# A change to a kernel

A Trainium2 kernel in raw Bass. Each change is traced through the code before it is run; then its result is given, and at the end why.

## The inputs

From the reference program:

~~~python
D_MODEL = 1024
BATCH = 1
SEQ = 256
DEPTH = 2
GRID_W = 64
CTX_LEN = 256
N_MIXERS = 3
N_POOL_LAYERS = len(range(0, DEPTH, N_MIXERS))
N_DIFF_LAYERS = len(range(1, DEPTH, N_MIXERS))
N_NAT_LAYERS = len(range(2, DEPTH, N_MIXERS))
D_FF = ((8 * D_MODEL // 3 + 255) // 256) * 256
N_MOD = 9
POOL_WINDOWS = (2, 4, 8, 16)
POOL_GROUPS = len(POOL_WINDOWS)
POOL_GW = D_MODEL // POOL_GROUPS
DIFF_HEADS = 8
DIFF_HD = D_MODEL // DIFF_HEADS // 2
NAT_HEADS = 16
NAT_HD = D_MODEL // NAT_HEADS
NAT_WIN_ROWS = 8
NAT_WIN_COLS = 16
ROPE_THETA = 10000.0
Q_BLOCK = 128
NORM_EPS = 1e-6
HEAD_DIM = 64
N_A_LAYERS = DEPTH // 2
N_B_LAYERS = DEPTH - N_A_LAYERS
MEM_LEN = 256
MEM_HEADS = 4
MEM_W = MEM_HEADS * HEAD_DIM
RWKV_HEADS = (D_MODEL - MEM_W) // HEAD_DIM
RWKV_W = RWKV_HEADS * HEAD_DIM
DECAY_LORA = 64
AAA_LORA = 64
GATE_LORA = 128
RWKV_SHIFT_W = 3 * RWKV_W + DECAY_LORA + AAA_LORA + GATE_LORA
A_IN_W = RWKV_SHIFT_W + MEM_W
DIL_GROUP_HEADS = 4
BLOCK = 128
def setup_inputs(seed=0):
    out = dict(first_inputs(seed))
    for name, value in second_inputs(seed + 1).items():
        if name != "x":
            out[name + "_2"] = value
    return out
def setup_inputs(seed=0):
    import zlib
    import numpy as np
    out = dict(_drawn_inputs(seed))
    spreads = {}
    factors = {'ffn_pre_norm_2': 4.526,
     'mix_norm_2': 3.098,
     'ffn_post_norm_2': 5.571,
     'mem_norm_2': 8.0,
     'mem_q_norm_2': 8.0,
     'mem_k_norm_2': 8.0,
     'a_w_up_2': 4.593,
     'a_a0_2': 3.288,
     'a_kk_scale_2': 51.008,
     'a_k_a_2': 5.88,
     'a_lnx_g_2': 26.386,
     'a_lnx_b_2': 53.551,
     'b_q_norm_2': 8.0,
     'kv_norm_2': 8.0,
     'kv_k_norm_2': 8.0,
     'rel_bias_2': 12.093}
    for name, (base, spread) in spreads.items():
        noise = np.random.default_rng([zlib.crc32(name.encode()), seed]).standard_normal(out[name].shape)
        drawn = base * np.exp(spread * noise) if base else spread * noise
        out[name] = __import__('jax').numpy.asarray(drawn.astype(out[name].dtype))
    for name, factor in factors.items():
        out[name] = (out[name] * factor).astype(out[name].dtype)
    return out
~~~

## The kernel

This version passes the check below. Parts that the changes do not touch are left out, as marked.

~~~python
import math
from contextlib import ExitStack
import numpy as np
import concourse.bass as bass
from concourse import mybir
D = 1024
KT = D // 128
NX = 256
NTOK = 512
DFF = 2816
GROUPS = DFF // 256
CHUNK = 2048
# ... lines 13 to 27 left out
def vector_columns():
# ... lines 29 to 34 left out
    at, col = {}, 0
# ... lines 36 to 40 left out
def constants():
    p = np.arange(128)
    half = p // 64
# ... lines 44 to 88 left out
    at, col, cols = {}, 0, []
# ... lines 90 to 94 left out
def pool_matrices():
    t, m = np.arange(NX), np.zeros((4, NX, NX), np.float32)
    for g, w in enumerate(POOL_WINDOWS):
        lo, hi = np.clip(t - w // 2, 0, NX - 1), np.clip(t - w // 2 + w - 1, 0, NX - 1)
# ... lines 99 to 123 left out
ADA_PLAN = ((6, 4), (8, 3), (2, 4))
# ... lines 125 to 130 left out
def ada_slots(f):
    ahead, per = ADA_PLAN[f]
    return [per + q % (ADA_SLOTS - per) for q in range(ahead)], per
def ada_fills(f, slot):
    ahead, per = ada_slots(f)
# ... lines 136 to 141 left out
FIRST = {}
TILE0 = []
DONE = []
for _kind, _i, _tiles in STREAM:
    FIRST[_kind, _i] = len(DONE)
# ... lines 147 to 157 left out
def pack(a):
    def cols(w, width=256):
# ... lines 160 to 174 left out
    for kind, i, _ in STREAM:
# ... lines 176 to 190 left out
        elif kind == "qkv":
            qkv = cols(a["diff_w_qkv"][0])
# ... lines 193 to 201 left out
    for name, col in at.items():
# ... lines 203 to 217 left out
def build(nc, W, ADA, CB, XT, MEMT, VEC, CST, PM, BT, REL, LAM, W0B, LORA, GUP, OUT, stop=None):
    f32, f32r = mybir.dt.float32, mybir.dt.float32r
    ACT, ALU, AX = mybir.ActivationFunctionType, mybir.AluOpType, mybir.AxisListType
    add, sub, mult, amax = ALU.add, ALU.subtract, ALU.mult, ALU.max
# ... lines 222 to 229 left out
    with ExitStack() as ctx:
        def sb(name, shape, dt=f32):
            return ctx.enter_context(nc.sbuf_tensor(name, shape, dt))
        def sem(name):
            return ctx.enter_context(nc.semaphore(name))
# ... lines 235 to 238 left out
        tsq = sb("tsq", [128, KT * NTOK])
        with nc.sbuf_tensor("hh", [128, KT, NTOK], f32r) as hh, nc.sbuf_tensor("hl", [128, KT, NTOK], f32r) as hl:
            pass
        with nc.sbuf_tensor("off_h", [128, SHIFT], f32), nc.sbuf_tensor("hh2", [128, KT, NTOK], f32r) as hh2, nc.sbuf_tensor("hl2", [128, KT, NTOK], f32r) as hl2:
            pass
        big = sb("big", [128, 2 * KT * NTOK + 64])
        with nc.sbuf_tensor("ah", [128, 2, NTOK], f32r) as ah, nc.sbuf_tensor("al", [128, 2, NTOK], f32r) as al:
            pass
        with nc.sbuf_tensor("off_a", [128, SHIFT], f32), nc.sbuf_tensor("ah2", [128, 2, NTOK], f32r) as ah2, nc.sbuf_tensor("al2", [128, 2, NTOK], f32r) as al2:
            pass
        hid = sb("hid", [128, 4 * NTOK + 64])
        wide, narrow = (hh, hl, ah, al), (hh2, hl2, ah2, al2)
# ... lines 251 to 258 left out
        rstd = sb("rstd", [128, NTOK])
        lamb = sb("lamb", [128, 256])
        cols = sb("cols", [128, 64])
        stay = sb("stay", [128, 20])
        ps_g = ctx.enter_context(nc.psum_tensor("ps_g", [128, 2, 512], f32))
        ps_u = ctx.enter_context(nc.psum_tensor("ps_u", [128, 2, 512], f32))
# ... lines 265 to 268 left out
        def C(name, n=128):
            return cst[:, cat[name]:cat[name] + n]
        ident, ones, blk = C("ident"), C("ones"), C("blk")
        BANK = [ps_g[:, 0, :], ps_g[:, 1, :], ps_u[:, 0, :], ps_u[:, 1, :]]
        HALVES = (slice(0, NX), slice(NX, NTOK))
        MEM_HALF = (HALVES[1], HALVES[0])
        w_here = [sem(f"w_here{s}") for s in range(SLOTS)]
        w_hi, w_lo = sem("w_hi"), sem("w_lo")
        mm_done = sem("mm_done")
        o_free = sem("o_free")
        c_in, c_late, x_in, m_in, pm_in, bt_in, rel_in, lora_in, lam_in = (sem(s) for s in (
            "c_in", "c_late", "x_in", "m_in", "pm_in", "bt_in", "rel_in", "lora_in", "lam_in"))
# ... lines 281 to 286 stand in the diff
        act_seq, dve_seq = sem("act_seq"), sem("dve_seq")
        y_hi, y_ready = sem("y_hi"), sem("y_ready")
        pl_mm, pl_copied = sem("pl_mm"), sem("pl_copied")
        lam_sum, lam_exp = sem("lam_sum"), sem("lam_exp")
        me_sq, me_sum, me_std, me_inv, me_t, me_hi, me_ready = (sem(n) for n in (
            "me_sq", "me_sum", "me_std", "me_inv", "me_t", "me_hi", "me_ready"))
        ro_mm, ro_sin, ro_done = sem("ro_mm"), sem("ro_sin"), sem("ro_done")
        sl_sq, sl_sum, sl_std, sl_inv, sl_back, sl_y = (sem(n) for n in ("sl_sq", "sl_sum", "sl_std", "sl_inv", "sl_back", "sl_y"))
        hn_sq, hn_sum, hn_std, hn_inv, hn_back, hn_done = (sem(n) for n in ("hn_sq", "hn_sum", "hn_std", "hn_inv", "hn_back", "hn_done"))
        at_s, at_m, at_e, at_p = sem("at_s"), sem("at_m"), sem("at_e"), sem("at_p")
        at_b = [sem(f"at_b{i}") for i in range(4)]
        at_t, at_c, at_o, at_y = sem("at_t"), sem("at_c"), sem("at_o"), sem("at_y")
        bi_row, bi_sb, bi_dram = sem("bi_row"), sem("bi_sb"), sem("bi_dram")
        rw = {n: sem("rw_" + n) for n in (
            "move", "shift", "lora", "z", "zb", "zs", "a_mm", "a_act", "a_free", "g_mm", "g_act", "sq", "ss", "std", "inv", "back", "kk", "bsq", "bsum", "bout", "bon",
            "cum", "dec", "feat", "tp", "tm", "lp", "lmask", "p", "pm", "t", "ti", "tt", "tit", "mv", "mvx", "tx", "txs", "rp", "rps",
            "lpm", "mp", "mpm", "tib", "gz", "gzs", "s", "ss2", "y", "y_in", "yout", "mean", "cen", "var", "vstd", "vinv", "vback", "fin")}
        q_sq = sem("q_sq")
        out_done = sem("out_done")
# ... lines 306 to 319 left out
        ROWS = [slice(row, row + 4) for row in ADA_ROWS]
# ... lines 321 to 372 left out
        bias = [cut(scr, at, 768, "p (g n) -> p g n", g=3) for at in (8192, 8960, 0, 768)]
# ... lines 374 to 410 left out
        def att_diff(g0):
            units = []
# ... lines 413 to 420 left out
        def att_mem(l):
            units = []
            for h in range(4):
                k, r = HEADS(h)
                for tt in range(2):
                    t = slice(tt * 128, (tt + 1) * 128)
                    units.append(dict(
                        scores=[((slice(0, 128), 0, slice(0, 256)), mem_q[l][r, k, t], mem_k[r, k, :])], width=256, subs=1, nb=2,
                        rows=r, v=[mem_v[:, b, h * 64:(h + 1) * 64] for b in range(2)],
                        y=y_all[r, (6 if l == 0 else 2) + k, t], bias=None))
            return units
        def att_dil():
            units = []
# ... lines 434 to 453 left out
        def qkv_bank(i):
            T = QKV_T0 + i
            return ps_o[:, T % BANKS if i < 4 else 2 + T % 2, :]
# ... lines 457 to 490 left out
        def _(pool):
# ... lines 492 to 497 left out
            def ada_load(b, slot, i=None, per=0):
                at = (b - ADA_B0) * 128
                rows = ADA[at:at + 128, :] if i is None else ADA[ds(i * (per * 128) + at, 128), :]
                pool.dma_start(ada_w[:, slot, :], rows).then_inc(ad_here[slot], 16)
            def ada_loads(f):
                (b0, _), (n, per) = ADA_RANGE[f], ADA_PLAN[f]
                ahead, _ = ada_ahead(f)
                ring = ADA_SLOTS - per
                for b, slot, _ in ahead[:ring]:
                    ada_load(b, slot)
                for s in range(per):
                    ada_load(b0 + n + s, s)
                for b, slot, _ in ahead[ring:]:
                    pool.wait_ge(ad_done, b - ring - ADA_B0 + 1)
                    ada_load(b, slot)
                with pool.Fori(0, GROUPS - 2) as i:
                    for s in range(per):
                        pool.wait_ge(ad_done, i * per + (b0 + n + s - ADA_B0 + 1))
                        ada_load(b0 + n + per + s, s, i, per)
                pool.wait_ge(ad_done, ADA_RANGE[f][1] - ADA_B0)
            ada_loads(0)
            pool.dma_start(pool_m.rearrange("p g b n -> p (g b n)"), PM).then_inc(pm_in, 16)
            ada_loads(1)
            ada_loads(2)
            pool.dma_start(cst[:, cat["cos"]:ncst], CST[:, cat["cos"]:ncst]).then_inc(c_late, 16)
            pool.wait_ge(mm_done, DONE[FIRST["qkv", 0]])
            pool.dma_start(mem_x, MEMT).then_inc(m_in, 16)
            pool.wait_ge(o_free, freed(TILE0[FIRST["ffn", 3]]))
            pool.dma_start(lora, LORA).then_inc(lora_in, 16)
            pool.dma_start(gup, GUP).then_inc(lora_in, 16)
            pool.wait_ge(mm_done, DONE[FIRST["a_in", 0] - 1])
            pool.dma_start(w0b, W0B).then_inc(lora_in, 16)
            pool.wait_ge(o_free, freed(TILE0[FIRST["ffn", 5]]))
            pool.dma_start(mem_x, MEMT).then_inc(m_in, 16)
            pool.dma_start(bt, BT).then_inc(bt_in, 16)
            pool.wait_ge(bi_sb, 3)
            pool.dma_start(bass.AP(bias_rows, 0, [[512, 4], [2048, 3], [1, 512]]), rowb.rearrange("p (g n) -> p g n", g=3)).then_inc(bi_dram, 16)
            pool.wait_ge(bi_dram, 16)
            for u, unit in enumerate(ATT[3]):
                j, tt = unit["bias"]
                if u >= NB:
                    pool.wait_ge(at_m, DIL0 + u - NB + 1)
                pool.dma_start(bias[u % NB], bass.AP(bias_rows, j * 512 + tt * 128, [[1, 128], [2048, 3], [1, 256]])).then_inc(at_b[u % NB], 16)
# ... lines 541 to 543 left out
        def _(act):
            hh, hl, ah, al = wide
            st = {"seq": 0, "k": 0, "t": 0, "h": 0, "hn": 0, "y": 0, "late": []}
            def link(ins):
                st["seq"] += 1
                ins.then_inc(act_seq, 1)
                act.wait_ge(act_seq, st["seq"])
            def split_hi(n, i=None, step=1, per=SLOTS):
# ... lines 552 to 554 left out
                act.wait_ge(w_here[n % SLOTS], off * (16 * per // SLOTS) + 16 * (n // SLOTS + 1))
                if n >= SLOTS:
                    act.wait_ge(mm_done, off * step + DONE[n - SLOTS])
                nc.scalar.activation(whi[:, n % SLOTS, :], wraw[:, n % SLOTS, :], ACT.Copy).then_inc(w_hi, 1)
            def square(src, N, ready, d):
                ready(act, d)
                nc.scalar.activation(tsq[:, d * NTOK:d * NTOK + N], src(d)[:, 0:N], ACT.Square).then_inc(nm_sq, 1)
            def norm(src, N, B, mode, ready, n, part=None, squared=False, again=False, memory=None, early=False, then=None, o=0, rows=range(KT)):
                k = st["k"]
                st["k"] += not again
                if st["h"]:
                    act.wait_ge(h_ready, st["h"])
                if not again:
                    nc.scalar.activation(cols[:, 61:62], C("eps", 1), ACT.Sqrt)
                    for d in range(0 if not squared else KT, KT):
                        square(src, N, ready, d)
                    if memory is not None or early:
                        split_hi(st["late"].pop())
# ... lines 573 to 600 stand in the diff
                    split_hi(st["late"].pop())
            def after(n):
                return lambda eng, d: eng.wait_ge(o_free, freed(TILE0[n] - KT + d + 1))
            def memory_squares(l):
                act.wait_ge(m_in, 16 * (l + 1))
                for d in range(KT):
                    nc.scalar.activation(mem_sq[d], mem_x[:, d, :], ACT.Square).then_inc(me_sq, 1)
            def memory_std(l):
                act.wait_ge(me_sum, l + 1)
                nc.scalar.activation(rstd[:, NX:NTOK], ps_u[:, 0, 0:NX], ACT.Sqrt, bias=C("eps", 1), scale=1.0 / D).then_inc(me_std, 1)
            def memory_hi(l):
                if l:
                    act.wait_ge(mm_done, DONE[FIRST["ffn", 6] - 1])
                for d in range(KT):
                    act.wait_ge(me_t, l * KT + d + 1)
                    nc.scalar.activation(hh[:, d, MEM_HALF[l]], mem_t[d], ACT.Copy).then_inc(me_hi, 1)
            def memory_out(l, q):
                n = FIRST["memkv", l]
                act.wait_ge(mm_done, DONE[n - 1] + q + 1)
                src = ps_o[:, (TILE0[n] + q) % BANKS, 0:NX]
                dst = mem_k[:, q, :] if q < 2 else mem_v[:, q - 2, :]
                nc.scalar.activation(dst, src, ACT.Copy).then_inc(o_free, 1)
            def ffn(f, N):
# ... lines 624 to 626 left out
                def silu(done, group):
                    act.wait_ge(mm_done, done)
                    if group is not None:
                        act.wait_ge(u_mul, group)
                    nc.scalar.activation(sg[:, :, 0:N], ps_g[:, :, 0:N], ACT.Silu).then_inc(g_act, 1)
                def hidden(group):
                    act.wait_ge(u_mul, group + 1)
                    nc.scalar.activation(ah[:, :, 0:N], tmp[:, :, 0:N], ACT.Copy).then_inc(a_hi, 1)
                per, step, _, _, n_down, n_last = ffn_pass(f)
                if f == 0:
                    act.wait_ge(cb_in, 16)
                    nc.scalar.activation(ada_c, ada_c, ACT.Silu).then_inc(ad_c, 1)
# ... lines 639 to 642 left out
                with act.Fori(0, GROUPS - 1) as i:
# ... lines 644 to 646 left out
                    act.wait_ge(mm_done, i * step + DONE[n_down])
# ... lines 648 to 657 left out
            def head_norm():
                st["hn"] += 1
                act.wait_ge(hn_sum, st["hn"])
                nc.scalar.activation(head_rows, BANK[3][0:16, 0:NX], ACT.Sqrt, bias=C("eps", 1)[0:16], scale=1.0 / 64).then_inc(hn_std, 1)
            def split_y(src, nt, width=NX):
                nc.scalar.activation(hh[:, 0:nt, 0:width], src, ACT.Copy).then_inc(y_hi, 1)
            def attention(a):
                U = ATT[a]
# ... lines 666 to 675 left out
                def exp(u):
                    g, unit = AT0[a] + u, U[u]
# ... lines 678 to 680 left out
                    bank = att_scores(g)
# ... lines 682 to 688 left out
            def subln_root(part):
                act.wait_ge(sl_sum, part + 1)
                nc.scalar.activation(subln_rows[part], subln_sums[part][32:40, 0:NX], ACT.Sqrt, bias=C("eps", 1)[32:40], scale=1.0 / 128).then_inc(sl_std, 1)
            def subln_hi(b):
                act.wait_ge(sl_y, b + 1)
                nc.scalar.activation(hh[:, 2 * b:2 * b + 2, 0:NX], y_all[:, 2 * b:2 * b + 2, :], ACT.Copy).then_inc(y_hi, 1)
            def recurrent_in():
                exp, copy = attention(1)
                n0 = FIRST["a_in", 0]
                for t, i in enumerate(A_IN):
                    act.wait_ge(mm_done, DONE[n0 - 1] + t + 1)
                    if i >= 20:
                        nc.scalar.activation(mem_q[0][:, t, :], in_bank(t), ACT.Copy).then_inc(o_free, 1)
# ... lines 702 to 812 left out
            nc.scalar.activation(sc[:], V("c", 0, 16), ACT.Silu).then_inc(ad_silu, 1)
            act.wait_ge(ad_silu, 1)
            nc.scalar.activation(cs[:, :, 0:2], sc[:].rearrange("p (v k) -> p k v", v=2), ACT.Copy).then_inc(ad_hi, 1)
# ... lines 816 to 823 left out
            def pool_copy(u):
                act.wait_ge(pl_mm, u + 1)
                if u >= 4:
                    act.wait_ge(mm_done, DONE[FIRST["pool", 0] - 1] + 2 * ((u - 4) // 2) + 2)
                nc.scalar.activation(pool_z[u % 4], pool_bank(u), ACT.Copy).then_inc(pl_copied, 1)
# ... lines 829 to 841 left out
            nc.scalar.activation(cols[:, 58:60], cols[:, 56:58], ACT.Exp).then_inc(lam_exp, 1)
            diff_attention()
            chunks("wo", 0, late=1)
            hh, hl, ah, al = narrow
# ... lines 846 to 851 left out
            norm(lambda d: x[:, d, :], NX, None, "split", lambda eng, d: eng.wait_ge(nm_t, t_final), FIRST["ffn", 4])
# ... lines 853 to 858 left out
            def decays(i):
# ... lines 860 to 865 left out
                nc.scalar.activation(dinv.rearrange("p (u n) -> p u n", u=2), cum[:, :, 0, :], ACT.Exp, scale=c0).then_inc(rw["dec"], 1)
            def token_major(i):
# ... lines 868 to 875 left out
                nc.scalar.activation(xs[i % 2][:, :, 0:64].rearrange("p (q u) n -> p q u n", q=2), al_, ACT.Copy).then_inc(rw["tm"], 1)
            def mv_out(i):
                act.wait_ge(rw["mv"], i + 1)
                nc.scalar.activation(xs[i % 2][:, :, 64:128], FREE[4][:, 0:256].rearrange(quarters, m=4), ACT.Copy).then_inc(rw["mvx"], 1)
            def tx_out(i):
                act.wait_ge(rw["tx"], i + 1)
                nc.scalar.activation(tx, FREE[0].rearrange(quarters, m=4), ACT.Copy).then_inc(rw["txs"], 1)
# ... lines 883 to 896 left out
            nc.scalar.activation(head_rows, BANK[3][0:16, 0:NX], ACT.Sqrt, bias=C("lnx_eps", 1)[0:16], scale=1.0 / 64).then_inc(rw["vstd"], 1)
            act.wait_ge(at_y, AT0[2])
            for b in (3, 0, 1, 2):
                if b < 3:
                    act.wait_ge(rw["fin"], b + 1)
                nc.scalar.activation(hh[:, 2 * b:2 * b + 2, 0:NX], y_all[:, 2 * b:2 * b + 2, :], ACT.Copy).then_inc(y_hi, 1)
            chunks("a_out", 0, late=1)
            norm(lambda d: x[:, d, :], NX, None, "split", after(FIRST["ffn", 5]), FIRST["ffn", 5])
            ffn(5, NX)
            memory_squares(1)
            norm(lambda d: x[:, d, :], NX, None, "split", after(FIRST["kv", 0]), FIRST["kv", 0])
            memory_std(1)
            n = FIRST["kv", 0]
            for c in range(6):
                split_hi(n + c + SLOTS)
                if c in (0, 1):
# ... lines 913 to 918 stand in the diff
            chunks("memkv", 1)
            dilated_in()
            dilated_out()
            chunks("b_out", 0, late=1)
            norm(lambda d: x[:, d, :], NX, None, "split", after(FIRST["ffn", 7]), FIRST["ffn", 7])
            ffn(7, NX)
# ... lines 925 to 931 stand in the diff
                ins.then_inc(dve_seq, 1)
                dve.wait_ge(dve_seq, st["seq"])
            def split_lo(n, i=None, per=SLOTS):
                if n >= PADDED:
                    return
                dve.wait_ge(w_hi, n + 1 if i is None else i * per + (n + 1))
                tt_(wlo[:, n % SLOTS, :], wraw[:, n % SLOTS, :], whi[:, n % SLOTS, :].bitcast(f32), sub).then_inc(w_lo, 1)
            def memory_factor(l):
                dve.wait_ge(me_std, l + 1)
                nc.vector.reciprocal(rstd[:, NX:NTOK], rstd[:, NX:NTOK]).then_inc(me_inv, 1)
            def memory_norm(l):
                dve.wait_ge(me_inv, l + 1)
                dve.wait_ge(h_ready, st["h"])
                for d in range(KT + 3):
                    if d < KT:
                        stt(mem_t[d], mem_x[:, d, :], V("mem_norm_2", KT * l + d), rstd[:, NX:NTOK], mult, mult).then_inc(me_t, 1)
                    if d >= 3:
                        dve.wait_ge(me_hi, l * KT + d - 2)
                        tt_(hl[:, d - 3, MEM_HALF[l]], mem_t[d - 3], hh[:, d - 3, MEM_HALF[l]].bitcast(f32), sub).then_inc(me_ready, 1)
            def norm(src, N, A, B, mode, part=None, again=False, early=False, lag=1, o=0, rows=range(KT)):
                k = st["k"] - again
                st["k"] += not again
                if early:
# ... lines 955 to 968 stand in the diff
                def rest(d, j):
                    st["hi"] += 1
                    st["h"] += 1
                    dve.wait_ge(nm_hi, st["hi"])
                    t = tsq[:, d * NTOK + j * NX:d * NTOK + (j + 1) * NX]
                    at = slice(o + j * NX, o + (j + 1) * NX)
                    up = hh[:, d, at].bitcast(f32)
                    if B is None:
# ... lines 977 to 983 stand in the diff
                    rest(*units[q])
                    if max(ahead, q + 1 + lag) < len(units) and q + 1 + lag >= ahead:
                        scaled(*units[q + 1 + lag])
                while st["late"]:
                    split_lo(st["late"].pop())
            def out_tiles(n):
                for q in range(DONE[n] - (DONE[n - 1])):
                    dve.wait_ge(mm_done, DONE[n - 1] + q + 1)
                    yield ps_o[:, (TILE0[n] + q) % 4, :]
            def residual(src, d, N, gate):
                for j in range(N // NX):
                    ins = stt(x[:, d, HALVES[j]], src[:, HALVES[j]], gate(d, j), x[:, d, HALVES[j]], mult, add)
                ins.then_inc(o_free, 1)
            def ffn(f, N, gate):
                n0, g0 = FIRST["ffn", f], f * GROUPS
                per, step, _, n_up, n_down, n_last = ffn_pass(f)
                sg = tsq[:, 0:1024].rearrange("p (j n) -> p j n", j=2)
                tmp = tsq[:, 1024:2048].rearrange("p (j n) -> p j n", j=2)
                def product(group, done, last=True):
                    dve.wait_ge(mm_done, done)
# ... lines 1004 to 1006 left out
                    tt_(tmp[:, :, 0:N], sg[:, :, 0:N], ps_u[:, :, 0:N], mult).then_inc(u_mul, 1)
# ... lines 1008 to 1010 left out
                def down(n, done):
                    for d in range(KT):
                        dve.wait_ge(mm_done, done + (d + 1))
                        residual(ps_o[:, (TILE0[n] + d) % BANKS, :], d, N, gate)
                ahead, per_ada, fills, b0 = (), 0, (), 0
# ... lines 1016 to 1045 left out
            def ada_block(b, slot, here, i=None, per=0):
                n, off = b - ADA_B0, 0 if i is None else i * per
                dve.wait_ge(ad_here[slot], here if i is None else i * 16 + here)
# ... lines 1049 to 1052 left out
                stt(ada_junk[:, 0, :], ada_w[:, slot, :], 1.0, ada_c[:, 0, :], mult, mult, accum_out=mod_col(b, 0, i, per)).then_inc(ad_left, 1)
                if n:
                    dve.wait_ge(ad_done, off + n)
                stt(ada_junk[:, 1, :], ada_w[:, slot, :], 1.0, ada_c[:, 1, :], mult, mult, accum_out=mod_col(b, 1, i, per)).then_inc(ad_done, 1)
            def ada_out(n, c):
                rows = ada_rows[ROWS[c % 3], 256 * (c // 3):256 * (c // 3 + 1)]
                dve.wait_ge(mm_done, DONE[n])
                nc.vector.tensor_copy(rows, ps_o[0:4, TILE0[n] % BANKS, 0:256]).then_inc(o_free, 1)
# ... lines 1061 to 1080 left out
            def ada_ready():
                st["col"] += 1
                nc.vector.memset(cols[:, 60:61], 0.0).then_inc(ad_col, 1)
# ... lines 1084 to 1146 left out
            def attention(a):
                U = ATT[a]
                def maximum(u):
                    g, unit = AT0[a] + u, U[u]
# ... lines 1151 to 1153 left out
                    bank = att_scores(g)
# ... lines 1155 to 1167 left out
                def normalise(u):
                    g, unit = AT0[a] + u, U[u]
# ... lines 1170 to 1181 left out
                def result(u):
                    g, unit = AT0[a] + u, U[u]
# ... lines 1184 to 1276 left out
            half = lambda d, j: 0.5
# ... lines 1278 to 1306 left out
            hh, hl, ah, al = narrow
# ... lines 1308 to 1566 left out
            def dilated_in():
# ... lines 1568 to 1590 left out
                dve.wait_ge(hn_done, st["hn"] - 1)
# ... lines 1592 to 1605 left out
            def dilated_out():
# ... lines 1607 to 1609 left out
                def low(k):
                    st["y"] += 1
                    dve.wait_ge(y_hi, st["y"])
                    tt_(hl[:, k, 0:NX], y_all[:, k, :], hh[:, k, 0:NX].bitcast(f32), sub).then_inc(y_ready, 1)
# ... lines 1614 to 1633 left out
                for c in range(2):
                    for j in range(4):
                        dve.wait_ge(mm_done, DONE[n + c - 1] + j + 1)
# ... lines 1637 to 1645 left out
        def _(pe):
            hh, hl, ah, al = wide
            st = {"k": 0, "h": 0, "hn": 0, "y": 0, "sums": 0}
            mm = nc.tensor.matmul
            def chunk(n, i=None, per=SLOTS):
                pe.wait_ge(w_lo, n + 1 if i is None else i * per + (n + 1))
# ... lines 1652 to 1654 left out
            def mm3(out, a, b, first, last):
                mm(out, a[1], b[0], start=first, stop=False)
                mm(out, a[0], b[1], start=False, stop=False)
                return mm(out, a[0], b[0], start=False, stop=last)
# ... lines 1659 to 1669 left out
            def norm(N, split=True, part=None, again=False, idle=True):
                if again:
# ... lines 1672 to 1674 left out
                if part is not None:
                    ada_turn()
                if idle:
                    keep_clock(N // 64 - 1 if part is None else 3, BANK[3])
                st["k"], st["sums"] = st["k"] + 1, 0
                if split:
                    st["h"] += KT * (N // NX)
            def tile(n, q):
                T = TILE0[n] + q
# ... lines 1684 to 1691 stand in the diff
                    out = tile(n, j)
                    for k in range(rows):
                        c = slice(j * 128, (j + 1) * 128)
                        ins = mm3(out[:, 0:N], (w[0][:, k, c], w[1][:, k, c]), (hh[:, k, t0:t0 + N], hl[:, k, t0:t0 + N]), k == 0, k == rows - 1)
                    ins.then_inc(mm_done, 1)
                    if into_x is not None:
                        sum_squares(N, into_x + j + 1 - LAG)
                    if then is not None:
                        then(j)
            def project_first(n, N, of=None, count=2):
                ready = split_input(of or N)
                w = [weights(chunk(n + b), 256) for b in range(count)]
                out = [tile(n + b, j)[:, 0:N] for b in range(count) for j in range(2)]
                for k in range(KT):
                    ready(k)
                    for b in range(count):
                        for j in range(2):
                            c = slice(j * 128, (j + 1) * 128)
                            ins = mm3(out[2 * b + j], (w[b][0][:, k, c], w[b][1][:, k, c]), (hh[:, k, 0:N], hl[:, k, 0:N]), k == 0, k == KT - 1)
                            if k == KT - 1:
                                ins.then_inc(mm_done, 1)
            def project_tokens(n, ntok, t0=0):
                w = weights(chunk(n), 256)
                for q in range(ntok // 128):
                    out, c = tile(n, q), slice(t0 + q * 128, t0 + (q + 1) * 128)
                    for k in range(KT):
                        ins = mm3(out[:, 0:256], (hh[:, k, c], hl[:, k, c]), (w[0][:, k, :], w[1][:, k, :]), k == 0, k == KT - 1)
                    ins.then_inc(mm_done, 1)
            def ffn(f, N, o=0):
                n0, g0 = FIRST["ffn", f], f * GROUPS
                per, _, tiles, n_up, n_down, n_last = ffn_pass(f)
                ready = split_input(N)
# ... lines 1724 to 1737 stand in the diff
                        for k in range(KT):
                            c = slice(j * 128, (j + 1) * 128)
                            ins = mm3(bank[:, j, 0:N], (w[0][:, k, c], w[1][:, k, c]), (hh[:, k, h], hl[:, k, h]), k == 0, k == KT - 1)
                    ins.then_inc(mm_done, 1)
                def down(n, T, group, i=None, last=False):
                    w = weights(chunk(n, i, per), D)
                    pe.wait_ge(a_ready, group + 1)
                    for d in range(KT):
                        pe.wait_ge(o_free, T + (d + 1))
                        for k in range(2):
                            c = slice(d * 128, (d + 1) * 128)
                            ins = mm3(ps_o[:, (TILE0[n] + d) % BANKS, 0:N], (w[0][:, k, c], w[1][:, k, c]), (ah[:, k, 0:N], al[:, k, 0:N]), k == 0, k == 1)
                        ins.then_inc(mm_done, 1)
# ... lines 1751 to 1760 left out
            def ada(n):
# ... lines 1762 to 1767 left out
                ins.then_inc(mm_done, 1)
# ... lines 1769 to 1773 left out
            def head_sums(nt, idle=2):
                st["hn"] += 1
                keep_clock(idle, BANK[3])
                pe.wait_ge(hn_sq, st["hn"])
# ... lines 1778 to 1780 left out
            def head_spread(nt, banks=BANK):
                pe.wait_ge(hn_inv, st["hn"])
# ... lines 1783 to 1790 left out
            def attention(a):
                U = ATT[a]
                def scores(u):
                    g, unit = AT0[a] + u, U[u]
# ... lines 1795 to 1798 left out
                    bank = att_scores(g)
# ... lines 1800 to 1802 left out
                def flip(u):
                    g, unit = AT0[a] + u, U[u]
# ... lines 1805 to 1810 left out
                def values(u):
                    g, unit = AT0[a] + u, U[u]
# ... lines 1813 to 1824 left out
            def dilated_in():
                scores, flip, values = attention(2)
                n = FIRST["b_q", 0]
                def half(t, h):
# ... lines 1829 to 1833 left out
                    if h:
                        ins.then_inc(mm_done, 1)
# ... lines 1836 to 1847 left out
                ready, w = split_input(NX), weights(chunk(n), 256)
                for j in range(2):
                    pe.wait_ge(o_free, TILE0[n] + j + 3)
                for k in range(KT):
                    ready(k)
                    for j in range(2):
                        c = slice(j * 128, (j + 1) * 128)
                        ins = mm3(q_bank(j), (w[0][:, k, c], w[1][:, k, c]), (hh[:, k, HALVES[1]], hl[:, k, HALVES[1]]), k == 0, k == KT - 1)
                        if k == KT - 1:
                            ins.then_inc(mm_done, 1)
                for t in range(2, 8):
                    half(t, 0)
                    if t == 2:
                        st["hn"] += 1
                        pe.wait_ge(hn_sq, st["hn"])
# ... lines 1863 to 1866 left out
                    if t == 3:
                        pe.wait_ge(hn_done, st["hn"])
# ... lines 1869 to 1881 left out
            def dilated_out():
# ... lines 1883 to 1885 left out
                def part(j, rows):
# ... lines 1887 to 1890 left out
                pe.wait_ge(hn_done, st["hn"])
# ... lines 1892 to 1903 left out
                for j in (0, 1):
                    part(j, (2, 3, 0))
                values(7)
                for j in (2, 3):
                    part(j, (2, 3, 0))
                y_split()
                for j in range(4):
                    part(j, (1,)).then_inc(mm_done, 1)
            def diff_first():
                n = FIRST["qkv", 0]
                ready = split_input(NTOK)
# ... lines 1915 to 1927 stand in the diff
                pe.wait_ge(o_free, QKV_T0 + i + 3)
                if kind[:4] == "rope":
                    made = QKV.index(("q", c, 1) if kind == "rope q" else ("k", c, 1))
                    pe.wait_ge(o_free, freed(QKV_T0 + made + 1))
                    mm(out.rearrange("p (a n) -> p a n", a=2), C("perm"), rope_input(kind, c), start=True, stop=True).then_inc(mm_done, 1)
                    return
                for k in range(KT):
                    if kind == "v":
                        ins = mm3(out[:, 0:256], (hh[:, k, s], hl[:, k, s]), (w[0][:, k, :], w[1][:, k, :]), k == 0, k == KT - 1)
                    else:
                        N = NX if kind == "q" else NTOK
                        ins = mm3(out[:, 0:N], (w[0][:, k, s], w[1][:, k, s]), (hh[:, k, 0:N], hl[:, k, 0:N]), k == 0, k == KT - 1)
                ins.then_inc(mm_done, 1)
# ... lines 1941 to 1981 left out
            def subln_sum(part, h0, h1):
                pe.wait_ge(c_late, 16)
                pe.wait_ge(sl_sq, part + 2)
# ... lines 1985 to 1989 left out
            def subln_back(part, h0, h1):
                pe.wait_ge(sl_inv, part + 1)
# ... lines 1992 to 1997 left out
            def diff_out():
# ... lines 1999 to 2010 left out
                for j in range(2):
# ... lines 2012 to 2014 left out
                    ins.then_inc(mm_done, 1)
# ... lines 2016 to 2067 left out
            hh, hl, ah, al = narrow
# ... lines 2069 to 2096 left out
            def recurrent_first():
                n = FIRST["a_in", 0]
                ready, w = split_input(NX), weights(chunk(n), 256)
# ... lines 2100 to 2410 left out
~~~

## The check

Each version is built for the chip and then run in the instruction-level simulator with its race detector on. The run must end, and the outputs must be finite and agree with the reference within bounds. A version can fail by a data race, a semaphore race, a deadlock, NaN or inf, wrong values, a read of memory that it has not written, or a refusal by the build. The simulator fills memory that was never written with NaN and refuses most reads of bytes that still belong to an earlier tile. The race detector takes semaphore waits and drains, with what follows from them, as order. Queue order serves between TensorE's matmuls and transposes, except in the row-tile case below; on another engine it does not order a compute instruction's write after an earlier compute instruction's read, whatever the distance. It also counts as data races, when nothing orders them, two engines on one PSUM bank and 32-partition quadrant, reads included; two matmuls from different row tiles of one tiling mode into one bank and quadrant; and two Pool instructions in which different Q7 cores both read or both write the same 16 partitions, the cores being counted from each operand's start partition. A wait on an engine's compute instruction covers its earlier compute instructions. Most reads of SBUF or PSUM bytes last written under another tensor's name are refused, padding included.

## Change 1, to the kernel above

~~~diff
--- before.py
+++ after.py
@@ -281,6 +281,7 @@
         nm_sq, nm_sum, nm_std, nm_rstd = sem("nm_sq"), sem("nm_sum"), sem("nm_std"), sem("nm_rstd")
         nm_t, nm_hi, h_ready = sem("nm_t"), sem("nm_hi"), sem("h_ready")
         g_act, u_mul, a_hi, a_ready = sem("g_act"), sem("u_mul"), sem("a_hi"), sem("a_ready")
+        nm_std0, nm_rstd0 = sem("nm_std0"), sem("nm_rstd0")
         ad_silu, ad_hi, ad_lo, ad_zero, ad_turn, ad_col = (sem(n) for n in ("ad_silu", "ad_hi", "ad_lo", "ad_zero", "ad_turn", "ad_col"))
         ad_here = [sem(f"ad_here{s}") for s in range(ADA_SLOTS)]
         cb_in, ad_c, ad_left, ad_done = (sem(n) for n in ("cb_in", "ad_c", "ad_left", "ad_done"))
@@ -573,28 +574,34 @@
                     if memory is not None:
                         memory_out(memory, 0)
                     act.wait_ge(nm_sum, k + 1)
-                    nc.scalar.activation(rstd[:, 0:N], ps_g[:, 0, 0:N], ACT.Sqrt, bias=C("eps", 1), scale=1.0 / D).then_inc(nm_std, 1)
+                    by_half = N == NTOK and then is None
+                    if by_half:
+                        nc.scalar.activation(rstd[:, HALVES[0]], ps_g[:, 0, HALVES[0]], ACT.Sqrt, bias=C("eps", 1), scale=1.0 / D).then_inc(nm_std0, 1)
+                    rest = HALVES[1] if by_half else slice(0, N)
+                    nc.scalar.activation(rstd[:, rest], ps_g[:, 0, rest], ACT.Sqrt, bias=C("eps", 1), scale=1.0 / D).then_inc(nm_std, 1)
                 if memory is not None:
                     memory_out(memory, 1)
                 if n and mode == "split":
                     act.wait_ge(mm_done, DONE[n - 1])
                 if part is not None:
                     act.wait_ge(ad_col, (1, 3, 5, 6)[part])
-                for d in rows:
-                    for j in range(N // NX):
-                        st["t"] += 1
-                        if mode == "final":
-                            continue
-                        act.wait_ge(nm_t, st["t"])
-                        src_t = tsq[:, d * NTOK + j * NX:d * NTOK + (j + 1) * NX]
-                        dst = hh[:, d, o + j * NX:o + (j + 1) * NX]
-                        if B is None:
-                            nc.scalar.activation(dst, src_t, ACT.Copy).then_inc(nm_hi, 1)
-                        else:
-                            nc.scalar.activation(dst, src_t, ACT.Identity, bias=B(d, j)).then_inc(nm_hi, 1)
-                        st["h"] += 1
-                        if then is not None:
-                            then(2 * d + j)
+                units = [(d, j) for d in rows for j in range(N // NX)]
+                if N == NTOK and then is None:
+                    units.sort(key=lambda unit: unit[1])
+                for d, j in units:
+                    st["t"] += 1
+                    if mode == "final":
+                        continue
+                    act.wait_ge(nm_t, st["t"])
+                    src_t = tsq[:, d * NTOK + j * NX:d * NTOK + (j + 1) * NX]
+                    dst = hh[:, d, o + j * NX:o + (j + 1) * NX]
+                    if B is None:
+                        nc.scalar.activation(dst, src_t, ACT.Copy).then_inc(nm_hi, 1)
+                    else:
+                        nc.scalar.activation(dst, src_t, ACT.Identity, bias=B(d, j)).then_inc(nm_hi, 1)
+                    st["h"] += 1
+                    if then is not None:
+                        then(2 * d + j)
                     if memory is not None and d % 4 == 3:
                         memory_out(memory, 2 + d // 4)
                 while st["late"]:
@@ -913,6 +920,7 @@
                     norm(lambda d: x[:, d, :], NX, None, "split", None, FIRST["kv", 0], again=True, o=NX, rows=range(4 * c, 4 * c + 4))
                 if c == 3:
                     head_norm()
+            nc.scalar.activation(cols[:, 61:62], C("eps", 1), ACT.Silu)
             memory_hi(1)
             ffn(6, NX)
             norm(lambda d: x[:, d, :], NX, None, "split", after(FIRST["memkv", 1]), FIRST["memkv", 1], memory=1, o=NX)
@@ -925,7 +933,7 @@
         @block.vector
         def _(dve):
             hh, hl, ah, al = wide
-            st = {"seq": 0, "k": 0, "t": 0, "hi": 0, "h": 0, "hn": 0, "y": 0, "back": 0, "col": 0, "late": []}
+            st = {"seq": 0, "k": 0, "t": 0, "hi": 0, "h": 0, "hn": 0, "y": 0, "back": 0, "col": 0, "wide": 0, "late": []}
             stt, tt_, ts_ = nc.vector.scalar_tensor_tensor, nc.vector.tensor_tensor, nc.vector.tensor_scalar
             def link(ins):
                 st["seq"] += 1
@@ -955,14 +963,29 @@
                     split_lo(st["late"].pop())
                 if part:
                     ada_part(part)
-                if not again:
+                by_half = N == NTOK and lag == 1
+                def factor(half):
                     dve.wait_ge(nm_std, k + 1)
-                    nc.vector.reciprocal(rstd[:, 0:N], rstd[:, 0:N]).then_inc(nm_rstd, 1)
+                    nc.vector.reciprocal(rstd[:, half], rstd[:, half]).then_inc(nm_rstd, 1)
+                if by_half:
+                    st["wide"] += 1
+                    dve.wait_ge(nm_std0, st["wide"])
+                    nc.vector.reciprocal(rstd[:, HALVES[0]], rstd[:, HALVES[0]]).then_inc(nm_rstd0, 1)
+                elif not again:
+                    factor(slice(0, N))
                 if part == 0:
                     ada_part(part)
-                dve.wait_ge(nm_rstd, k + 1)
+                if by_half:
+                    dve.wait_ge(nm_rstd0, st["wide"])
+                else:
+                    dve.wait_ge(nm_rstd, k + 1)
                 units = [(d, j) for d in rows for j in range(N // NX)]
+                if by_half:
+                    units.sort(key=lambda unit: unit[1])
                 def scaled(d, j):
+                    if by_half and (d, j) == (0, 1):
+                        factor(HALVES[1])
+                        dve.wait_ge(nm_rstd, k + 1)
                     dst = src(d)[:, HALVES[j]] if mode == "final" else tsq[:, d * NTOK + j * NX:d * NTOK + (j + 1) * NX]
                     stt(dst, src(d)[:, HALVES[j]], A(d, j), rstd[:, HALVES[j]], mult, mult).then_inc(nm_t, 1)
                     st["t"] += 1
@@ -977,7 +1000,7 @@
                         tt_(hl[:, d, at], t, up, sub).then_inc(h_ready, 1)
                     else:
                         stt(hl[:, d, at], t, B(d, j), up, add, sub).then_inc(h_ready, 1)
-                ahead = len(units) if mode == "final" else max(lag + 1, N // NX + 1)
+                ahead = len(units) if mode == "final" else lag + 1
                 for unit in units[:ahead]:
                     scaled(*unit)
                 for q in range(len(units) if mode == "split" else 0):
@@ -1684,8 +1707,8 @@
                 pe.wait_ge(o_free, T + 1)
                 return ps_o[:, T % 4, :]
             def split_input(N):
-                h0, per = st["h"] - KT * (N // NX), N // NX
-                return lambda k: pe.wait_ge(h_ready, h0 + (k + 1) * per)
+                h0 = st["h"] - KT * (N // NX)
+                return lambda k: pe.wait_ge(h_ready, h0 + k + 1)
             def project(n, N, rows=KT, width=256, t0=0, into_x=None, then=None):
                 w = weights(chunk(n), width)
                 for j in range(width // 128):
@@ -1724,14 +1747,15 @@
                 h = slice(o, o + N)
                 def first_halves():
                     w = [weights(chunk(n), 256) for n in (n0, n0 + 1)]
-                    for k in range(KT):
-                        ready(k)
-                        for b, bank in enumerate((ps_g, ps_u)):
-                            for j in range(2):
-                                c = slice(j * 128, (j + 1) * 128)
-                                ins = mm3(bank[:, j, 0:N], (w[b][0][:, k, c], w[b][1][:, k, c]), (hh[:, k, h], hl[:, k, h]), k == 0, k == KT - 1)
-                            if k == KT - 1:
-                                ins.then_inc(mm_done, 1)
+                    for part, h_, out in ((0, HALVES[0], HALVES[0]), (1, HALVES[1], HALVES[1])) if N == NTOK else ((0, h, HALVES[0]),):
+                        for k in range(KT):
+                            ready(k + KT * part)
+                            for b, bank in enumerate((ps_g, ps_u)):
+                                for j in range(2):
+                                    c = slice(j * 128, (j + 1) * 128)
+                                    ins = mm3(bank[:, j, out], (w[b][0][:, k, c], w[b][1][:, k, c]), (hh[:, k, h_], hl[:, k, h_]), k == 0, k == KT - 1)
+                                if k == KT - 1 and out.stop == N:
+                                    ins.then_inc(mm_done, 1)
                 def half(bank, n, i=None):
                     w = weights(chunk(n, i, per), 256)
                     for j in range(2):
@@ -1915,13 +1939,14 @@
                 w = [weights(chunk(n + b), 256) for b in range(2)]
                 for i in range(4):
                     pe.wait_ge(o_free, QKV_T0 + i + 1)
-                for k in range(KT):
-                    ready(k)
-                    for i in range(4):
-                        b, c, N = i // 2, slice(i % 2 * 128, i % 2 * 128 + 128), NTOK if i // 2 else NX
-                        ins = mm3(qkv_bank(i)[:, 0:N], (w[b][0][:, k, c], w[b][1][:, k, c]), (hh[:, k, 0:N], hl[:, k, 0:N]), k == 0, k == KT - 1)
-                        if k == KT - 1:
-                            ins.then_inc(mm_done, 1)
+                for part, half in enumerate(HALVES):
+                    for k in range(KT):
+                        ready(k + KT * part)
+                        for i in range(2 * part, 4) if part else range(4):
+                            b, c = i // 2, slice(i % 2 * 128, i % 2 * 128 + 128)
+                            ins = mm3(qkv_bank(i)[:, half], (w[b][0][:, k, c], w[b][1][:, k, c]), (hh[:, k, half], hl[:, k, half]), k == 0, k == KT - 1)
+                            if k == KT - 1 and part == b:
+                                ins.then_inc(mm_done, 1)
             def diff_tile(i, w):
                 kind, c, j = QKV[i]
                 out, s = qkv_bank(i), slice(j * 128, (j + 1) * 128)
~~~

### Trace

1. Hunks in order.
 - Semaphores: `nm_std0`, `nm_rstd0`.
 - ACT norm: the Sqrt of `ps_g[:, 0, 0:N]` into `rstd` is split at column 256 when `N == NTOK and then is None`; units are sorted half-first; the `memory_out` line falls under the unit loop.
 - ACT: an unsignalled Silu into `cols[:, 61:62]` before `memory_hi(1)`.
 - DVE: key `"wide"`; reciprocal by half; sorted units; `ahead` becomes `lag + 1`.
 - PE `split_input`: threshold `h0 + k + 1`.
 - PE `first_halves`: two column halves of `ps_g`/`ps_u`.
 - PE `diff_first`: two column halves over `qkv_bank(0..3)`.

2. Semaphore counts. A wide ACT norm increments `nm_std0` once and `nm_std` once (second half). DVE waits `nm_std0` at `st["wide"]`, raised once per wide norm, then `factor(HALVES[1])` waits `nm_std` at `k + 1`. `nm_rstd` gets one increment per norm on either path, so its later `k + 1` waits still count right. The semaphore names visible, with the slot lists estimated, come to roughly 150, against the 256 on the core, of which some are reserved.

3. Do ACT and DVE agree on which norms are split? ACT tests `then is None`, DVE tests `lag == 1`. The one place that needs both exceptions is a wide norm with `then(2 * d + j)`. Its call lines are left out, so the pairing of `then` with a different `lag` cannot be confirmed. Printed norms after `narrow` pass NX and neither flag fires.

4. DVE order for N=512, lag 1: units are (0,0)..(7,0),(0,1)..(7,1). `ahead`=2: scaled 0 and 1. q=0: rest 0; 2 < 16 and 2 >= 2, scaled 2. q=6: rest (6,0), then scaled index 8 = (0,1), which first runs `factor(HALVES[1])` and waits `nm_rstd`. q=13 issues index 15; q=14 gives 16, not below 16. Every unit is scaled exactly once. For NX with lag 1 the old `max(2, 2)` is also 2. With larger lag, `lag + 1` is the old value as soon as lag >= 2. With lag 0, q=0 issues index 1, still complete.

5. Can this deadlock with ACT? ACT issues both Sqrts before any unit, so `nm_std` does not depend on `nm_t`. ACT unit 8 waits `nm_t` 9, which DVE issues after rest (6,0), needing `nm_hi` 7. ACT reaches 7 from `nm_t` 7. No cycle. `ada_part` keeps its place relative to the first-half factor; the moved reciprocal has no other waiter in the printed lines.

6. Read-after-write on `rstd`: `nm_rstd0` guards half 0, the `nm_rstd` wait guards half 1. DVE may invert columns 0:256 while ACT writes 256:512: disjoint bytes. ACT's writes over an earlier norm's `rstd` follow `act.wait_ge(h_ready, st["h"])`.

7. PSUM hazard: PE's first matmul into `ps_g[:, 0, HALVES[0]]` now needs only `h_ready` at h0+1. Could ACT still be reading `ps_g[:, 0, HALVES[1]]` for the second Sqrt, on the same bank? `h_ready` h0+1 follows DVE's `dve.wait_ge(nm_hi, st["hi"])`, and that `nm_hi` comes from an ACT instruction issued after the second Sqrt. A wait on an engine's compute instruction covers its earlier compute instructions, so the read is ordered before the write.

8. `first_halves`, N=512. Part 0: k=0..7 with `ready(k)` waiting h0+1..h0+8, exactly the units (k,0), reading `hh[:, k, 0:256]`. Part 1 waits h0+9..h0+16, the units (k,1). Each bank's first group ends at k=7 before the second group's `start`. The Trainium skill's PSUM page says a first matmul clears bits, not data, over the bank, and warns of two groups open at once; here the groups are closed in turn, so the first half's sums stay. `out.stop == N` holds only at 512, so `mm_done` gets one increment for each of the two chunks, as before. For N=256 the one tuple has `out.stop` 256 and reads `h`, which carries `o`.

9. `diff_first`. Part 0: i=0..3 on columns 0:256; i=0,1 (`b`=0) increment at k=7. Part 1: i=2,3 on columns 256:512; `part == b` at 1, increments 2 and 3. Order 0,1,2,3 is kept, total 4. The four tiles are in `T % BANKS` for consecutive T, and the second `start` in tiles 2 and 3 follows the close of its first group.

10. What else leaned on `mm_done` of tiles 0 and 1? Before, their increment implied all 16 `h_ready`; now only 8. A consumer that writes into `tsq` or `hh` on the strength of that increment would race with DVE `rest` for half 1. If DVE is the consumer, it comes after its own norm loop, with the last `rest` before it, but queue order alone does not order a write after that read. If ACT is, DVE may still read `tsq[:, d * NTOK + 256:...]`. The lines that copy the q tiles, and their destination, are left out. Writing into `hh` or `hl` would already have raced with the later `diff_tile` reads, so only `tsq`-like scratch is exposed. This stays an open possibility, not a finding.
 In the FFN, Silu writes `sg` in `tsq` only after `mm_done` from part 1, which followed h0+16: closed.

11. `split_input` elsewhere. NX: per was 1, threshold unchanged. `project_first(..., of=...)` waits h0+k+1 and reads `hh[:, k, 0:N]`; with N=256 after a half-sorted norm, or a normal norm followed by `again` passes at `o=NX`, unit k is the first one needed. With N=512 there it would read too early; its callers are left out, and the `of` argument suggests N smaller than the norm's width.
 A wide norm with `then` stays d-major, so it would break if its consumer used `split_input`; that consumer too is left out.

12. `memory_out` now runs once per unit. With N=NX each d has one unit, so d=3 and d=7 fire once each. The printed call with `memory=1` has NX, and `MEM_HALF[0]` being `HALVES[1]` fits an NX norm for layer 0. Counts hold.

13. The Silu into `cols[:, 61:62]`: output is a dummy, the same column that norm's Sqrt writes. The previous write is at the head of the kv norm, and the `again` norms wait `h_ready`, reached through later `nm_hi`, so that write is covered. The next write, in the memkv norm, comes after `h_ready` waits and FFN 6's waits. DVE's memset touches column 60 only. `C("eps", 1)` is already read by norms. Operands are SBUF, fp32, legal.

14. Weighing. The printed lines hold: counts, group order and data guards all close. The riskiest new access is PE's write of `ps_g` bank 0 after one `h_ready`, closed by `dve.wait_ge(nm_hi, st["hi"])`. Left over are unseen call sites: the `then`/`lag` pairing, `project_first` widths, and a q consumer that writes `tsq` early. A race there would be the likeliest failure; the forecast is a pass.

Verdict before the run: it passes the check (chance of passing: 76 in 100).

### Result

The version failed with a data race.

~~~text
RaceCondition: Single-core race (core 0)
WRITE(x) without proper synchronization with prior op READ(x) which is DVE instruction #1181, but this WRITE is only synchronized with DVE instructions through #1180. The current op is SDMA packets on SWDGE queue 0 (qPoolDynamic) engines 0,1,2,3,4,5,6,7,8,9,10,11,12,13,14,15 (#132 on engine 0).
Prior Instruction I-3138 : DVE TensorScalarPtr out=[dt.float32@tsq_set+768:[[4096, 128], [1, 256]]] in=[dt.float32@x_set+768:[[4096, 128], [1, 256]], dt.float32@acol_set+67:[[96, 128], [1, 1]], dt.float32@rstd_set+256:[[512, 128], [1, 256]]] op0=AluOpType.mult reverse0=False op1=AluOpType.mult reverse1=False apply_transpose=False is_tensor_scalar_addr=False is_scalar_tensor_tensor=True is_tensor_tensor_scan=False negate_second_output=False  update:S[nm_t]++1
Current Instruction I-292 :  PL DMACopy wait:S[mm_done]>=349 out=[dt.float32@x_set+256:[[4096, 128], [512, 8], [1, 256]]] in=[dt.float32@in_MEMT_set:[[256, 1024], [1, 1], [1, 256]]] queue=qPoolDynamic mode=Copy oob_is_err=True cce_op=AluOpType.bypass single_packet=False ant_dge_precooked=False  update:S[m_in]+=16
~~~

## Trying a fix

The current line is Pool's `mem_x` load. It waits for `mm_done` 349 and writes columns 256:512 of every 512-column block of `x`. The prior line, DVE #1181, is `scaled(1, 1)`: it reads `x_set+768` and writes `tsq_set+768`. The sorted DVE loop issues `rest(7, 0)` at q=7, then `scaled(1, 1)`. So #1180 gives the eighth `h_ready`, all that `diff_first` now needs before signalling tiles 0 and 1 in part 0. Formerly that signal followed all sixteen. Step 10 saw the weaker `mm_done`, but looked only at `tsq` and `hh`. The load needs a signal from part 1, whose last `ready` waits for the sixteenth `h_ready`. Moving Pool's wait two increments on keeps the split; delaying the q increments would undo it. The printed FFN signals already follow part 1.

~~~diff
--- before.py
+++ after.py
@@ -522,5 +522,5 @@
             ada_loads(2)
             pool.dma_start(cst[:, cat["cos"]:ncst], CST[:, cat["cos"]:ncst]).then_inc(c_late, 16)
-            pool.wait_ge(mm_done, DONE[FIRST["qkv", 0]])
+            pool.wait_ge(mm_done, DONE[FIRST["qkv", 0]] + 2)
             pool.dma_start(mem_x, MEMT).then_inc(m_in, 16)
             pool.wait_ge(o_free, freed(TILE0[FIRST["ffn", 3]]))
~~~

Two increments past the old threshold come from tiles 2 and 3, issued after `ready(15)`. The sixteenth `h_ready` follows every `scaled` read of `x`, so the load is ordered. No deadlock should arise: the four tiles' `o_free` waits and both weight chunks precede part 0, and part 1 needs only this norm. No semaphore count changes. The remaining risk is a left-out q consumer that writes scratch still read by DVE, which the first race may have hidden. Chance of passing: 83 in 100.

The patched version passed the check.

The pass confirms that a wait on a part 1 signal orders the load after the `x` reads. The patch cures the fault; Pool's load can no longer overlap part 1's matmuls. It was not run on a chip. One phrase overstates: "delaying the q increments would undo it". The half-by-half matmuls would remain; only the early q signal would go. That `+ 2` means tile 3 rests on the left-out `DONE` lines.

## Why change 1 failed

The deciding rule, from the check, is that a write must be ordered after another engine's earlier read of the same bytes, by semaphore waits or drains and what follows from them. Before the change, `ready(7)` waited for all 16 units, so the signals of tiles 0 and 1 gave that cover. The Trainium skill's architecture overview calls unsynchronised access to the same memory a real hazard, so a chip could load memory tokens over the norm's input before DVE has read it (not run).

The trace in hindsight. Step 10 went wrong. It saw that the increment of tiles 0 and 1 "implied all 16 `h_ready`; now only 8", then considered only DVE and ACT as consumers and concluded "only `tsq`-like scratch is exposed". It assumed that every waiter on that count was a copy of the q tiles.

The printed Pool code holds `pool.wait_ge(mm_done, DONE[FIRST["qkv", 0]])` directly before `pool.dma_start(mem_x, MEMT)`. A load of an input needs no matmul result, so that wait was likely there to guard bytes about to be reused. The norm's input, `src(d)[:, HALVES[j]]`, is read by `scaled`, and step 4's loop puts indices 9 to 15 after rest (7,0). The alias of `mem_x` with `x` is in an unprinted line, but the wait made it a live suspicion to follow.

The last step then said that the data guards close, which Pool's wait disproves. For early waiters on that count it kept only "a q consumer that writes `tsq` early". Steps 4 and 9 count correctly; their results were never joined to Pool's wait.

To carry over. When a change lets a count rise after less earlier work than before, find every wait on that count on every engine, Pool's DMA loads included. Check which reads and writes the old count covered and the new one does not, and whether another wait still orders them.
